# A change to a kernel

A Trainium2 kernel in Tile. Each change is traced through the code before it is run; then its result is given, and at the end why.

## The inputs

From the reference program:

~~~python
D_MODEL = 1024
BATCH = 1
SEQ = 1024
DEPTH = 1
EPS = 1e-5
D_SSD = D_MODEL
SSD_HEAD_DIM = 64
SSD_HEADS = D_SSD // SSD_HEAD_DIM
SSD_GROUPS = 2
SSD_HEADS_PER_GROUP = SSD_HEADS // SSD_GROUPS
SSD_STATE = 128
CONV_WIDTH = 4
CHUNK = 128
D_XBC = D_SSD + 2 * SSD_GROUPS * SSD_STATE
D_ATTN = D_MODEL
ATTN_HEADS = 8
ATTN_QK_DIM = 64
ATTN_V_DIM = D_ATTN // ATTN_HEADS
D_QK = ATTN_HEADS * 2 * ATTN_QK_DIM
Q_BLOCK = 128
D_MIX = D_SSD + D_ATTN
SPLITS = [D_SSD,
          D_SSD + D_XBC,
          D_SSD + D_XBC + SSD_HEADS,
          D_SSD + D_XBC + SSD_HEADS + D_QK,
          D_SSD + D_XBC + SSD_HEADS + 2 * D_QK,
          D_SSD + D_XBC + SSD_HEADS + 2 * D_QK + D_ATTN]
D_IN_PROJ = SPLITS[-1] + D_ATTN
kernel_name = 'hybrid_ssd_diffattn_block'
_drawn_inputs = setup_inputs
def setup_inputs(seed: int = 0) -> dict:
    key = jax.random.key(seed)
    ks = jax.random.split(key, 18)
    f32 = jnp.float32
    x = jax.random.normal(ks[0], (BATCH, SEQ, D_MODEL), f32)
    norm_gain = 1.0 + 0.02 * jax.random.normal(ks[1], (DEPTH, D_MODEL), f32)
    w_in = jax.random.normal(ks[2], (DEPTH, D_MODEL, D_IN_PROJ), f32) * D_MODEL ** -0.5
    conv_w = jax.random.normal(ks[3], (DEPTH, CONV_WIDTH, D_XBC), f32) * CONV_WIDTH ** -0.5
    conv_b = 0.02 * jax.random.normal(ks[4], (DEPTH, D_XBC), f32)
    u = jax.random.uniform(ks[5], (DEPTH, SSD_HEADS), f32)
    dt0 = jnp.exp(u * (math.log(0.1) - math.log(0.001)) + math.log(0.001))
    dt_bias = dt0 + jnp.log(-jnp.expm1(-dt0))
    a_log = jnp.log(jax.random.uniform(ks[6], (DEPTH, SSD_HEADS), f32, 1.0, 16.0))
    d_skip = 1.0 + 0.1 * jax.random.normal(ks[7], (DEPTH, SSD_HEADS), f32)
    ssd_norm_gain = 1.0 + 0.02 * jax.random.normal(ks[8], (DEPTH, D_SSD), f32)
    lambda_q1 = 0.1 * jax.random.normal(ks[9], (DEPTH, ATTN_QK_DIM), f32)
    lambda_k1 = 0.1 * jax.random.normal(ks[10], (DEPTH, ATTN_QK_DIM), f32)
    lambda_q2 = 0.1 * jax.random.normal(ks[11], (DEPTH, ATTN_QK_DIM), f32)
    lambda_k2 = 0.1 * jax.random.normal(ks[12], (DEPTH, ATTN_QK_DIM), f32)
    subln_gain = 1.0 + 0.02 * jax.random.normal(ks[13], (DEPTH, ATTN_V_DIM), f32)
    w_out = jax.random.normal(ks[14], (DEPTH, D_MIX, D_MODEL), f32) * D_MIX ** -0.5
    final_norm_gain = 1.0 + 0.02 * jax.random.normal(ks[15], (D_MODEL,), f32)
    return {'x': x, 'norm_gain': norm_gain, 'w_in': w_in, 'conv_w': conv_w,
            'conv_b': conv_b, 'dt_bias': dt_bias, 'a_log': a_log, 'd_skip': d_skip,
            'ssd_norm_gain': ssd_norm_gain, 'lambda_q1': lambda_q1,
            'lambda_k1': lambda_k1, 'lambda_q2': lambda_q2, 'lambda_k2': lambda_k2,
            'subln_gain': subln_gain, 'w_out': w_out, 'final_norm_gain': final_norm_gain}
def setup_inputs(seed=0):
    import zlib
    import numpy as np
    out = dict(_drawn_inputs(seed))
    spreads = {}
    factors = {'conv_b': 3.783,
     'ssd_norm_gain': 21.381,
     'lambda_q1': 35.295,
     'lambda_k1': 51.372,
     'lambda_k2': 29.048,
     'subln_gain': 39.536,
     'final_norm_gain': 8.181,
     'lambda_q2': 8.0}
    for name, (base, spread) in spreads.items():
        noise = np.random.default_rng([zlib.crc32(name.encode()), seed]).standard_normal(out[name].shape)
        drawn = base * np.exp(spread * noise) if base else spread * noise
        out[name] = __import__('jax').numpy.asarray(drawn.astype(out[name].dtype))
    for name, factor in factors.items():
        out[name] = (out[name] * factor).astype(out[name].dtype)
    return out
~~~

## The kernel

This version passes the check below. Parts that the changes do not touch are left out, as marked.

~~~python
from contextlib import ExitStack
import concourse.bass as bass
import concourse.tile as tile
from concourse import mybir
from concourse._compat import with_exitstack
from concourse.masks import make_identity
F32 = mybir.dt.float32
F32R = mybir.dt.float32r
BF16 = mybir.dt.bfloat16
AF = mybir.ActivationFunctionType
ALU = mybir.AluOpType
AX = mybir.AxisListType
P = 128
S = 1024
D = 1024
NT = S // P
ND = D // P
HALF = 512
EPS = 1e-5
HEADS = 8
DT_COLS = slice(2560, 2576)
B_Z, B_XBC, B_Q, B_K, B_V, B_ZA = 0, 8, 20, 28, 36, 44
N_ROWS = 77
MASKED = -1.0e30
LAMBDA_INIT = 0.8 - 0.6
LN_1024 = 6.931471805599453
SQ_MAX = 3.4028234663852886e38 * 2.0**-24
O_MAX = 1.9e19
# ... lines 29 to 39 left out
):
    nc = tc.nc
    V, A, G, T = nc.vector, nc.scalar, nc.gpsimd, nc.tensor
    dma = nc.sync.dma_start
    const = ctx.enter_context(tc.tile_pool(name="const", bufs=1))
    big = ctx.enter_context(tc.tile_pool(name="big", bufs=1))
    sm = ctx.enter_context(tc.tile_pool(name="sm", bufs=4))
    psum = ctx.enter_context(tc.tile_pool(name="psum", bufs=1, space=bass.MemoryType.PSUM))
    dram = ctx.enter_context(tc.tile_pool(name="dram", bufs=1, space=bass.MemoryType.DRAM))
    def big_tile(tag, bufs, shape, dt=F32, name=None):
        return big.tile(shape, dt, tag=tag, bufs=bufs, name=name or tag)
    def tA(shape, dt=F32, name="tA"):
        return big_tile("A", 4, shape, dt, name)
    def tB(shape, dt=F32, name="tB"):
        return big_tile("B", 3, shape, dt, name)
    def tG(shape, dt=F32, name="tG"):
        return big_tile("G", 13, shape, dt, name)
    def tH(shape, dt=F32, name="tH"):
        return big_tile("H", 5, shape, dt, name)
    def tK(shape, dt=F32, name="tK"):
        return big_tile("K", 4, shape, dt, name)
    def tRaw(name="raw"):
        return big_tile("raw", 2, [P, ND, P], F32, name)
    def ps_mm():
        return psum.tile([P, HALF], F32, tag="mm", bufs=2, name="mm")
    ps_pool = [None]
    def ps_s():
        return ps_pool[0].tile([P, S], F32, tag="S", bufs=2, name="S")
    def ps_1():
        return ps_pool[0].tile([P, HALF], F32, tag="S1", bufs=4, name="S1")
    def ps_t():
        return psum.tile([P, HALF], F32, tag="tp", bufs=1, name="tp")
    def ps_o():
        return psum.tile([P, HALF], F32, tag="o", bufs=1, name="o")
    def bcast(ap, n):
        return bass.AP(ap.tensor, ap.offset, [[0, P], [1, n]])
    xf = x.flatten_outer_dims()
    of = out.flatten_outer_dims()
    w_out2 = w_out.flatten_outer_dims()
    tt_d = {
        (k0, k1): [dram.tile([k1 - k0, P, HALF], F32, name=f"tt_d{k0}_{n}") for n in range(2)]
        for k0, k1 in ((0, 4), (4, 8), (8, 12), (12, 15), (15, 16))
    }
    def tt_of(k, t):
        (k0, _), tiles = next((ks, v) for ks, v in tt_d.items() if ks[0] <= k < ks[1])
        return tiles[t // 4], k - k0
    acs_d = dram.tile([P, P], F32, name="acs_d")
    def load_raw(blocks, name):
        raws = []
        for n, b in enumerate(blocks):
            raw = tRaw(f"raw_{name}{n}")
            dma(raw, w_blocks[b])
            raws.append(raw)
        return raws
    ident = const.tile([P, P], F32, name="ident")
# ... lines 95 to 104 left out
    raw_bc0 = [tA([P, ND, P], name=f"raw_bc0{n}") for n in range(2)]
    for n, raw in enumerate(raw_bc0):
# ... lines 107 to 109 left out
    vecs = const.tile([P, 3, 16], F32, name="vecs")
    dma(vecs, bass.AP(vectors.tensor, vectors.offset, [[0, P], [16, 3], [1, 16]]))
    lams = tK([P, 6, 64], name="lams")
    dma(lams[:, 0:4, :], bass.AP(vectors.tensor, vectors.offset + 48, [[0, P], [64, 4], [1, 64]]))
    half_pow = const.tile([P, 8], F32, name="half_pow")
    V.memset(half_pow, -0.5)
    junk = const.tile([P, P], BF16, name="junk")
    pp = ps_o()
    T.transpose(pp[:, :P], prow, ident)
    cwb = const.tile([P, 60], F32, name="cwb")
    ng = const.tile([P, 8], F32, name="ng")
    A.activation(ng, pp[:, 60:68], AF.Copy)
    A.activation(cwb, pp[:, 0:60], AF.Copy, scale=0.5)
    sg = const.tile([P, 8], F32, name="sg")
    A.activation(sg, pp[:, 68:76], AF.Copy, scale=0.5)
    g8 = const.tile([P, 1], F32, name="g8")
    A.activation(g8, pp[:, 76:77], AF.Copy, scale=0.5 * (1.0 - LAMBDA_INIT))
    ps_pool[0] = tc.tile_pool(name="psum_ssd", bufs=1, space=bass.MemoryType.PSUM)
    phase = ExitStack()
    ps_pool[0] = phase.enter_context(ps_pool[0])
    uh = [big_tile("u", 4, [P, ND, HALF], F32R, f"uh{n}") for n in range(2)]
    ul = [big_tile("u", 4, [P, ND, HALF], F32R, f"ul{n}") for n in range(2)]
    def rsqrt_mean(ss, n, scale, name):
        m = sm.tile([P, n], F32, tag=f"ms{n}", name=f"m_{name}")
        G.tensor_scalar(m, ss, scale, EPS, ALU.mult, ALU.add)
        r = sm.tile([P, n], F32, tag=f"rs{n}", name=f"r_{name}")
        G.tensor_tensor(r, m, half_pow[:, :n], ALU.pow)
        return r
    for half in range(2):
        for t in range(4 * half, 4 * half + 4):
            ss = sm.tile([P, 1], F32, tag="ss1", name=f"ssx{t}")
            A.activation(tH([P, D], BF16, "sqx"), x_t[t], AF.Square, accum_out=ss)
            r = rsqrt_mean(ss, 1, 1.0 / D, f"x{t}")
            V.tensor_scalar(x_t[t], x_t[t], r, None, ALU.mult)
        for d in range(ND):
            pt = ps_t() if d == 4 else ps_o() if d == 5 else ps_1()
            for t in range(4):
                T.transpose(pt[:, t * P : (t + 1) * P], x_t[4 * half + t][:, d * P : (d + 1) * P], ident)
            A.activation(uh[half][:, d, :], pt, AF.Copy, scale=ng[:, d : d + 1])
            V.scalar_tensor_tensor(
                ul[half][:, d, :], pt, ng[:, d : d + 1], uh[half][:, d, :].bitcast(F32), op0=ALU.mult, op1=ALU.subtract
            )
    def load_w(b0, b1, name, raws=None):
        hi = big_tile("whi", 2, [P, ND, 2 * P], F32R, f"hi_{name}")
        lo = big_tile("wlo", 2, [P, ND, 2 * P], F32R, f"lo_{name}")
        for n, raw in enumerate(raws or load_raw((b0, b1), name)):
            cut = slice(n * P, (n + 1) * P)
            A.activation(hi[:, :, cut], raw, AF.Copy)
            V.tensor_tensor(lo[:, :, cut], raw, hi[:, :, cut].bitcast(F32), ALU.subtract)
        return hi, lo
    def proj_ch(w, n, half, ps):
        hi, lo = w
        cut = slice(n * P, (n + 1) * P)
        for d in range(ND):
            T.matmul(ps, hi[:, d, cut], uh[half][:, d, :], start=(d == 0), stop=False)
            T.matmul(ps, hi[:, d, cut], ul[half][:, d, :], start=False, stop=False)
            T.matmul(ps, lo[:, d, cut], uh[half][:, d, :], start=False, stop=(d == ND - 1))
    def proj_tok(w, t, ps):
        hi, lo = w
        half, cut = t // 4, slice((t % 4) * P, (t % 4 + 1) * P)
        for d in range(ND):
            T.matmul(ps, uh[half][:, d, cut], hi[:, d, :], start=(d == 0), stop=False)
            T.matmul(ps, uh[half][:, d, cut], lo[:, d, :], start=False, stop=False)
            T.matmul(ps, ul[half][:, d, cut], hi[:, d, :], start=False, stop=(d == ND - 1))
    tri = const.tile([P, P], F32, name="tri")
    G.memset(tri, 1.0)
# ... lines 176 to 178 left out
    nega = const.tile([P, 16], F32, name="nega")
    A.activation(nega, vecs[:, 1, :], AF.Exp)
    V.tensor_scalar(nega, nega, -1.0, None, ALU.mult)
    def const_tile(name):
        return const.tile([P, NT, 16], F32, name=name)
    def heads_bc(ap):
        return ap.unsqueeze(1).to_broadcast([P, NT, 16])
    dts, acs, ea, dec, cd = (const_tile(n) for n in ("dts", "acs", "ea", "dec", "cd"))
    def flat(ap):
        return ap.rearrange("p t h -> p (t h)")
    dtmp = tH([P, 4, NT, 16], name="dtmp")
    dtv, dta, dtb, dtc = (dtmp[:, n] for n in range(4))
    def find_dt():
        V.scalar_tensor_tensor(dta, dtv, -1.0, dtv, op0=ALU.mult, op1=ALU.min)
        A.activation(dta, dta, AF.Exp)
        V.tensor_scalar(dtb, dta, 2.0, None, ALU.add)
        V.reciprocal(dtb, dtb)
        V.tensor_tensor(dta, dta, dtb, ALU.mult)
        V.tensor_tensor(dtb, dta, dta, ALU.mult)
        V.tensor_scalar(dtc, dtb, 1.0 / 17.0, None, ALU.mult)
        for k in range(7, 0, -1):
            V.scalar_tensor_tensor(dtc, dtc, 1.0 / (2 * k + 1), dtb, op0=ALU.add, op1=ALU.mult)
        V.scalar_tensor_tensor(dtc, dtc, 1.0, dta, op0=ALU.add, op1=ALU.mult)
        V.tensor_scalar(dtv, dtv, 0.0, None, ALU.max)
        V.scalar_tensor_tensor(dts, dtc, 2.0, dtv, op0=ALU.mult, op1=ALU.add)
        V.tensor_tensor(dta, dts, heads_bc(nega), ALU.mult)
        ones = tK([P, P], name="ones")
        V.memset(ones, 1.0)
        pac = ps_1()
        T.matmul(pac[:, 0:P], tri, dta.rearrange("p t h -> p (t h)"), start=True, stop=True)
        T.matmul(pac[:, P : 2 * P], ones, dta.rearrange("p t h -> p (t h)"), start=True, stop=True)
        V.tensor_copy(flat(acs), pac[:, 0:P])
        V.tensor_tensor(flat(dec), pac[:, P : 2 * P], flat(acs), ALU.subtract)
        A.activation(flat(dec), flat(dec), AF.Exp)
        V.tensor_tensor(dec, dec, dts, ALU.mult)
        A.activation(flat(ea), flat(acs), AF.Exp)
        A.activation(flat(cd), pac[:, P : 2 * P], AF.Exp)
        pat = ps_1()
        T.transpose(pat[:, :P], flat(acs), ident)
        acsT = tH([P, P], name="acsT")
        V.tensor_copy(acsT, pat[:, :P])
        dma(acs_d, acsT)
    def conv_proj(w, n, j, half, raw, acc):
        ps = ps_mm()
        proj_ch(w, n, half, ps)
        cut = slice(half * HALF, (half + 1) * HALF)
        A.activation(raw[:, cut], ps, AF.Copy)
        A.activation(acc[:, cut], ps, AF.Identity, bias=cwb[:, 48 + j : 49 + j], scale=cwb[:, 36 + j : 37 + j])
    def conv_taps(j, raw, acc):
        for k in range(1, 4):
            c = 12 * (3 - k) + j
            V.scalar_tensor_tensor(
                acc[:, k:S], raw[:, 0 : S - k], cwb[:, c : c + 1], acc[:, k:S], op0=ALU.mult, op1=ALU.add
            )
        res = tG([P, S], name=f"cv{j}")
        A.activation(raw, acc, AF.Tanh)
        V.scalar_tensor_tensor(res, raw, 1.0, acc, op0=ALU.add, op1=ALU.mult)
        return res
    def conv(w, n, j):
        raw, acc = tB([P, S], name=f"cr{j}"), tB([P, S], name=f"ca{j}")
        for half in range(2):
            conv_proj(w, n, j, half, raw, acc)
        return conv_taps(j, raw, acc)
    def conv_first(w):
        two = [(make([P, S], name=f"cr{j}"), make([P, S], name=f"ca{j}")) for j, make in ((8, tB), (10, tA))]
        for half in range(2):
            for n in range(2):
                conv_proj(w, n, 8 + 2 * n, half, *two[n])
        return [conv_taps(8 + 2 * n, *two[n]) for n in range(2)]
    def h8(ap):
        return ap.unsqueeze(2).to_broadcast([P, 8, 64])
    def v8(ap):
        return ap.rearrange("p (h c) -> p h c", h=8)
    def proj_gate(w, q, z):
        ps = ps_mm()
        for b in range(2):
            proj_tok(w, 2 * q + b, ps[:, b * 256 : (b + 1) * 256])
        psv = ps.rearrange("p (b c) -> p b c", b=2)
        A.activation(z, psv, AF.Tanh, scale=0.5)
        V.scalar_tensor_tensor(z, z, 1.0, psv, op0=ALU.add, op1=ALU.mult)
    def proj_gate_half(w, half, name):
        z = tG([P, 4, 256], name=name)
        for a in range(2):
            proj_gate(w, 2 * half + a, z[:, 2 * a : 2 * a + 2, :])
        return z
    D3 = [(0, 3), (3, 6), (6, 8)]
    NZ = 2 * P + 16
    w_z0 = []
    for d0, d1 in D3:
        hi, lo = (tG([P, d1 - d0, NZ], F32R, f"wz_{n}{d0}") for n in ("hi", "lo"))
        for n, raw in enumerate(raw_z0 + [wdt_raw]):
            cut = slice(n * P, min(NZ, (n + 1) * P))
            if n == 1:
                V.tensor_copy(hi[:, :, cut], raw[:, d0:d1, :])
            else:
                A.activation(hi[:, :, cut], raw[:, d0:d1, :], AF.Copy)
            G.tensor_tensor(lo[:, :, cut], raw[:, d0:d1, :], hi[:, :, cut].bitcast(F32), ALU.subtract)
        w_z0 += [(hi[:, d, :], lo[:, d, :]) for d in range(d1 - d0)]
    def proj_first(half):
        z = tG([P, 4, 256], name=f"z00{half}")
        for t in range(4):
            ps = ps_mm()[:, :NZ]
            cut = slice(t * P, (t + 1) * P)
            for d in range(ND):
                hi, lo = w_z0[d]
                T.matmul(ps, uh[half][:, d, cut], hi, start=(d == 0), stop=False)
                T.matmul(ps, uh[half][:, d, cut], lo, start=False, stop=False)
                T.matmul(ps, ul[half][:, d, cut], hi, start=False, stop=(d == ND - 1))
            A.activation(z[:, t, :], ps[:, :256], AF.Tanh, scale=0.5)
            V.scalar_tensor_tensor(z[:, t, :], z[:, t, :], 1.0, ps[:, :256], op0=ALU.add, op1=ALU.mult)
            V.tensor_tensor(dtv[:, 4 * half + t, :], ps[:, 256:NZ], vecs[:, 0, :], ALU.add)
        return z
    def ssd_group(g):
        hs = slice(8 * g, 8 * g + 8)
        w = load_w(B_XBC + 8 + g, B_XBC + 10 + g, f"bc{g}", raw_bc0 if g == 0 else None)
        if g == 0:
            bT, cT = conv_first(w)
        else:
            bT, cT = conv(w, 0, 8 + g), conv(w, 1, 10 + g)
        b_s = tG([P, NT, P], name=f"b_s{g}")
        cbm = tG([P, NT, P], name=f"cbm{g}")
        for q in range(2):
            pt, po = ps_t(), ps_o()
            for t in range(4):
                cut, cc = slice(t * P, (t + 1) * P), slice((4 * q + t) * P, (4 * q + t + 1) * P)
                T.transpose(pt[:, cut], bT[:, cc], ident)
                T.matmul(po[:, cut], bT[:, cc], cT[:, cc], start=True, stop=True)
            A.activation(b_s[:, 4 * q : 4 * q + 4, :], pt.rearrange("p (t c) -> p t c", t=4), AF.Copy)
            V.tensor_tensor(
                cbm[:, 4 * q : 4 * q + 4, :],
# ... lines 309 to 313 left out
        for k in range(2):
            w = load_w(B_XBC + 4 * g + 2 * k, B_XBC + 4 * g + 2 * k + 1, f"xs{g}{k}")
            for n in range(2):
                xsT.append(conv(w, n, 4 * g + 2 * k + n))
        if g == 0:
            z0 = z_first
        else:
            zw = load_w(B_Z + 4 * g, B_Z + 4 * g + 1, f"z{g}0")
            z0 = [proj_gate_half(zw, half, f"z{g}0{half}") for half in range(2)]
        zw = load_w(B_Z + 4 * g + 2, B_Z + 4 * g + 3, f"z{g}1")
        z1 = {}
        def gate_tok(t, y):
            if t in (0, 2):
                pair = tK([P, 2, 256], name=f"z{g}1{t}")
                proj_gate(zw, t // 2, pair)
                z1.update({t + k: pair[:, k, :] for k in range(2)})
            for k, z in enumerate((z0[t // 4][:, t % 4, :], z1[t])):
                cut = slice(k * 256, (k + 1) * 256)
                V.tensor_tensor(y[:, cut], y[:, cut], z, ALU.mult)
            ss = sm.tile([P, 1], F32, tag="ss1", name=f"ssy{g}{t}")
            tT = tH([P, 4, P], name=f"tT{g}{t}")
            A.activation(tT.rearrange("p k c -> p (k c)"), y, AF.Square, accum_out=ss)
            r = rsqrt_mean(ss, 1, 1.0 / (4 * HALF), f"y{g}{t}")
            A.activation(y, y, AF.Copy, scale=r)
            po = ps_o()
            for k in range(4):
                T.transpose(po[:, k * P : (k + 1) * P], y[:, k * P : (k + 1) * P], ident)
            for k in range(4):
                A.activation(
                    tT[:, k, :], po[:, k * P : (k + 1) * P], AF.Copy, scale=sg[:, 4 * g + k : 4 * g + k + 1]
                )
            td = tt_of(4 * g, t)[0]
            dma(td[:, :, (t % 4) * P : (t % 4 + 1) * P].rearrange("k p s -> p k s"), tT)
        st = None
        for t in range(NT):
# ... lines 349 to 374 left out
            if t > 0:
                pyo = ps_1()
                T.matmul(pyo, cT[:, tc_], st, start=True, stop=True)
            if t < NT - 1:
                V.tensor_tensor(v8(xx[:, 1, :]), v8(pt), h8(dec[:, t, hs]), ALU.mult)
                pst = ps_1()
                T.matmul(pst, b_s[:, t, :], xx[:, 1, :], start=True, stop=True)
                st_new = tK([P, HALF], name=f"st{g}{t}")
                if t == 0:
                    A.activation(st_new, pst, AF.Copy)
                else:
                    G.tensor_tensor(v8(st_new), v8(st), h8(cd[:, t, hs]), ALU.mult)
                    V.tensor_tensor(st_new, st_new, pst, ALU.add)
            V.tensor_tensor(y, y, pyd, ALU.add)
            if t > 0:
                tmp = tH([P, HALF], name=f"yo{g}{t}")
                V.tensor_tensor(v8(tmp), v8(pyo), h8(ea[:, t, hs]), ALU.mult)
                G.tensor_tensor(y, y, tmp, ALU.add)
            if t < NT - 1:
                st = st_new
            if t == 3:
                z1_late = proj_gate_half(zw, 1, f"z{g}11")
                z1.update({4 + k: z1_late[:, k, :] for k in range(4)})
            if t > 0:
                gate_tok(t - 1, y_last)
            y_last = y
        gate_tok(NT - 1, y_last)
    z_first = [proj_first(half) for half in range(2)]
    find_dt()
    for g in range(2):
        ssd_group(g)
    phase.close()
    ps_pool[0] = ctx.enter_context(tc.tile_pool(name="psum_att", bufs=1, space=bass.MemoryType.PSUM))
    dist = tG([P, S], name="dist")
    G.iota(dist, pattern=[[1, S]], base=-(S - P), channel_multiplier=-1, allow_small_or_imprecise_dtypes=True)
    G.affine_select(
        out=dist, in_=dist, compare_op=ALU.is_ge, fill=MASKED, base=S - P, pattern=[[-1, S]], channel_multiplier=1
    )
    V.tensor_tensor(lams[:, 4:6, :], lams[:, 0:2, :], lams[:, 2:4, :], ALU.mult)
    ls = const.tile([P, 2], F32, name="ls")
    V.tensor_reduce(ls, lams[:, 4:6, :], AX.X, ALU.add)
    A.activation(ls, ls, AF.Exp)
    neglam = const.tile([P, 1], F32, name="neglam")
    V.tensor_tensor(neglam, ls[:, 1:2], ls[:, 0:1], ALU.subtract)
    V.tensor_scalar(neglam, neglam, -LAMBDA_INIT, None, ALU.add)
    def proj_qk(h):
        w = load_w(B_Q + h, B_K + h, f"qk{h}")
        scale = 0.125 * 2.0 ** (h + 1)
        qs, ks = [], []
        for half in range(2):
            pq = ps_mm()
            proj_ch(w, 0, half, pq)
            qm = [tG([P, 2, HALF], F32R, name=f"q{h}{half}{m}") for m in range(2)]
            for m in range(2):
                rows, other = slice(64 * m, 64 * m + 64), slice(64 - 64 * m, 128 - 64 * m)
                A.activation(qm[m][rows, 0, :], pq[rows, :], AF.Copy, scale=scale)
                V.scalar_tensor_tensor(
                    qm[m][rows, 1, :], pq[rows, :], scale, qm[m][rows, 0, :].bitcast(F32), op0=ALU.mult, op1=ALU.subtract
# ... lines 433 to 444 left out
    def proj_v(p):
        w = load_w(B_V + 2 * p, B_V + 2 * p + 1, f"v{p}")
        vs = []
        for half in range(2):
            v = tG([P, 4, 256], name=f"v{p}{half}")
            for a in range(2):
                ps = ps_mm()
                for b in range(2):
                    proj_tok(w, 4 * half + 2 * a + b, ps[:, b * 256 : (b + 1) * 256])
                A.activation(v[:, 2 * a : 2 * a + 2, :], ps.rearrange("p (b c) -> p b c", b=2), AF.Copy)
            vs.append(v)
        return vs
    def attend(h, half, qkc, vs):
# ... lines 458 to 461 left out
        sums = sm.tile([P, 2, 4], F32, tag="sums", name=f"sums{h}{half}")
        for ii in range(4):
# ... lines 464 to 466 left out
            small = sm.tile([P, 6], F32, tag="small", name=f"small{h}{i}")
# ... lines 468 to 533 left out
        ss = sm.tile([P, 4], F32, tag="ss4", name=f"sso{h}{half}")
# ... lines 535 to 542 left out
        inv = sm.tile([P, 4], F32, tag="inv", name=f"inv{h}{half}")
        V.reciprocal(inv, sums[:, 0, :])
        V.scalar_tensor_tensor(ss, ss, 2.0 * SQ_MAX, inv, op0=ALU.min, op1=ALU.mult)
        V.tensor_tensor(ss, ss, inv, ALU.mult)
        keep = sm.tile([P, 4], F32, tag="keep", name=f"keep{h}{half}")
        V.scalar_tensor_tensor(keep, ss, SQ_MAX, inv, op0=ALU.is_lt, op1=ALU.mult)
        V.tensor_scalar(ss, ss, SQ_MAX, None, ALU.min)
        r = rsqrt_mean(ss, 4, 2.0**24 / P, f"o{h}{half}")
        V.tensor_tensor(r, r, keep, ALU.mult)
        yield oc, r
    def gate(h, half, normed, z):
        vcut = slice((h % 2) * P, (h % 2 + 1) * P)
        oc, r = normed
        tt = tH([P, HALF], name=f"t{h}{half}")
        for ii in range(4):
            cut = slice(ii * P, (ii + 1) * P)
            V.scalar_tensor_tensor(
                tt[:, cut], oc[:, cut], r[:, ii : ii + 1], z[:, ii, vcut], op0=ALU.mult, op1=ALU.mult
            )
        pt = ps_t()
        for ii in range(4):
            cut = slice(ii * P, (ii + 1) * P)
            T.transpose(pt[:, cut], tt[:, cut], ident)
        tT = tH([P, HALF], name=f"tTa{h}{half}")
        A.activation(tT, pt, AF.Copy, scale=g8)
        td, k = tt_of(8 + h, 4 * half)
        A.dma_start(td[k], tT)
        if h == HEADS - 1 and half == 1:
            with tc.issue_after(s2_found):
                for q in range(2):
                    cut = slice(q * 256, (q + 1) * 256)
                    V.scalar_tensor_tensor(
                        s2[q, 4][:, 3, :], pt[:, cut], g8, s3_last[0][:, cut], op0=ALU.mult, op1=ALU.subtract
                    )
    NB = 8
    t_d = {n: dram.tile([NB, P, HALF] if n == 3 else [NB, 2, P, HALF], F32, name=f"t_d{n}") for n in (1, 2, 3, 4)}
    s3_d = dram.tile([NB, P, HALF], F32, name="s3_d")
    def w_quarter(kh, nh):
        src = w_out2[kh * D : (kh + 1) * D, nh * HALF : (nh + 1) * HALF]
        return src.rearrange("(a p) c -> a p c", p=P)
    def pin(ins):
        return tc.keep_in_program_order(ins)
    def sums_t(k):
        b11, b12, b21, b22 = (tK([P, HALF], name=f"b{i}{j}{k}") for i in range(1, 3) for j in range(1, 3))
        for raw, i, j in ((b22, 1, 1), (b12, 0, 1), (b11, 0, 0), (b21, 1, 0)):
            pin(dma(raw, w_quarter(i, j)[k]))
        yield
        def split(n, b):
            hi = tH([P, HALF], F32R, f"t{n}h{k}")
            A.activation(hi, b, AF.Copy)
            dma(t_d[n][k, 1], hi.bitcast(F32))
            V.tensor_tensor(b.bitcast(F32R), b, hi.bitcast(F32), ALU.subtract)
            dma(t_d[n][k, 0], b)
        t1, t2, t3, t4 = b22, b11, b12, b21
        pin(V.tensor_tensor(t3, t1, t3, ALU.subtract))
        dma(t_d[3][k], t3)
        V.tensor_tensor(t2, t3, t2, ALU.add)
        yield
        pin(V.tensor_tensor(t4, t4, t2, ALU.subtract))
        V.tensor_tensor(t1, t1, t2, ALU.subtract)
        yield
        split(2, t2)
        yield
        split(4, t4)
        split(1, t1)
        yield
    def sums_s(k):
        a11, a21 = ([tK([P, HALF], name=f"a{i}1{k + n}") for n in range(2)] for i in range(1, 3))
        for half, raws in enumerate((a11, a21)):
            for n, raw in enumerate(raws):
                td, j = tt_of(k + n, 4 * half)
                pin(dma(raw, td[j]))
        yield
        pin(V.tensor_tensor(a11[0], a11[0], a21[0], ALU.subtract))
        dma(s3_d[k], a11[0])
        V.tensor_tensor(a11[1], a11[1], a21[1], ALU.subtract)
        dma(s3_d[k + 1], a11[1])
        yield
    sums = [sums_t(k) for k in range(NB)] + [sums_s(k) for k in range(0, NB, 2)]
    def next_sums():
        if sums:
            try:
                next(sums[0])
            except StopIteration:
                sums.pop(0)
                next_sums()
    def raw_tile(shape, dt=F32, name=None):
        return big_tile("raw", 2, shape, dt, name)
    queued = []
    def dma_next(dst, src):
        if queued and queued[0] is not None:
            with tc.issue_after(queued[0]):
                queued[0] = dma(dst, src).ins
        else:
            ins = dma(dst, src).ins
            if queued:
                queued[0] = ins
    def b_tiles(name):
        return [big_tile("u", 4, [P, NB, HALF], F32R, f"{name}_{n}") for n in ("hi", "lo")]
    def prep_b(name, src, makers):
        hi, lo = b_tiles(name)
        k = 0
        for make, n in makers:
            raw = make([P, n, HALF], name=f"r{name}{k}")
            dma_next(raw, src[k : k + n].rearrange("a p c -> p a c"))
            cut = slice(k, k + n)
            A.activation(hi[:, cut, :], raw, AF.Copy)
            V.tensor_tensor(lo[:, cut, :], raw, hi[:, cut, :].bitcast(F32), ALU.subtract)
            k += n
        return hi, lo
    def load_b(name, parts):
        hi, lo = b_tiles(name)
        for k in range(0, NB, 2):
            for n, part in ((1, hi), (0, lo)):
                dma_next(part[:, k : k + 2, :].bitcast(F32), parts[k : k + 2, n].rearrange("a p c -> p a c"))
        return hi, lo
    def load_a(raw, th, kh, q, k0, n):
        k = k0
        while k < k0 + n:
            (b0, b1), tiles = next((ks, v) for ks, v in tt_d.items() if ks[0] <= 8 * kh + k < ks[1])
            e = min(k0 + n, b1 - 8 * kh)
            src = tiles[th][8 * kh + k - b0 : 8 * kh + e - b0, :, q * 256 : (q + 1) * 256]
            dma_next(raw[:, k - k0 : e - k0, :], src.rearrange("k p s -> p k s"))
            k = e
    def prep_a(name, q, cuts, piece):
        hi = big_tile("whi", 2, [P, NB, 256], F32R, f"{name}h{q}")
        lo = big_tile("wlo", 2, [P, NB, 256], F32R, f"{name}l{q}")
        for k0, k1 in zip(cuts, cuts[1:]):
            raw = piece(q, k0, k1 - k0)
            cut = slice(k0, k1)
            A.activation(hi[:, cut, :], raw, AF.Copy)
            V.tensor_tensor(lo[:, cut, :], raw, hi[:, cut, :].bitcast(F32), ALU.subtract)
        return hi, lo
    BY2, BY4, BY4_LAST = (0, 2, 4, 6, 8), (0, 4, 8), (0, 4, 7, 8)
    def piece_of(th, kh, make):
        def piece(q, k0, n):
            raw = make([P, n, 256], name=f"ra{th}{kh}{q}{k0}")
            load_a(raw, th, kh, q, k0, n)
            return raw
        return piece
    def load_s3(raw, q, k0, n):
        dma_next(raw, s3_d[k0 : k0 + n, :, q * 256 : (q + 1) * 256].rearrange("k p s -> p k s"))
    def piece_s3(q, k0, n):
        raw = tK([P, n, 256], name=f"s3{q}{k0}")
        load_s3(raw, q, k0, n)
        return raw
    s2, s3_last = {}, []
    def find_s2():
        s3_last.append(tH([P, HALF], name="s3_last"))
        dma(s3_last[0], s3_d[NB - 1])
        for q in range(2):
            for k0, n in ((0, 4), (4, 3)):
                raw = s2[q, k0] = tA([P, 4, 256], name=f"s2{q}{k0}")
                load_a(raw[:, :n, :], 1, 1, q, k0, n)
                sub = (raw_tile if (q, k0) == (1, 4) else tB)([P, n, 256], name=f"s3b{q}{k0}")
                load_s3(sub, q, k0, n)
                found = V.tensor_tensor(raw[:, :n, :], raw[:, :n, :], sub, ALU.subtract)
        return found.ins
    def piece_s2(q, k0, n):
        return s2[q, k0 // 4 * 4][:, k0 % 4 : k0 % 4 + n, :]
    def piece_s1(q, k0, n):
        raw = piece_of(0, 0, tB)(q, k0, n)
        V.tensor_tensor(raw, raw, s2[q, k0], ALU.add)
        return raw
    def piece_s4(q, k0, n):
        raw = piece_of(0, 1, tB)(q, k0, n)
        V.tensor_tensor(raw, raw, s2[q, k0], ALU.subtract)
        return raw
    def product(a, b, pieces=((0, HALF),)):
        (bh, bl) = b
        for i in range(4):
            th, tl = a[i // 2]
            cut = slice((i % 2) * P, (i % 2 + 1) * P)
            for c0, c1 in pieces if i == 3 else ((0, HALF),):
                ps = ps_mm()
                for k in range(NB):
                    T.matmul(ps[:, c0:c1], th[:, k, cut], bh[:, k, c0:c1], start=(k == 0), stop=False)
                    T.matmul(ps[:, c0:c1], th[:, k, cut], bl[:, k, c0:c1], start=False, stop=False)
                    T.matmul(ps[:, c0:c1], tl[:, k, cut], bh[:, k, c0:c1], start=False, stop=(k == NB - 1))
                yield i, c0, c1, ps[:, c0:c1]
    waiting = []
    def run(h, half, qkc, vs, at):
        unit = attend(h, half, qkc, vs)
        for n in range(4):
            next(unit)
            next_sums()
            if n in at and waiting:
                gate(*waiting.pop(0))
        return next(unit)
    for p in range(HEADS // 2):
        h = 2 * p
        qkc = proj_qk(h)
        vs = proj_v(p)
        even = []
        for half in range(2):
            even.append(run(h, half, qkc, vs, (1,)))
        zw = load_w(B_ZA + 2 * p, B_ZA + 2 * p + 1, f"za{p}")
        last = p == HEADS // 2 - 1
        zs = [proj_gate_half(zw, half, f"za{p}{half}") for half in range(1 if last else 2)]
        qkc = proj_qk(h + 1)
        if last:
            zs.append(proj_gate_half(zw, 1, f"za{p}1"))
        waiting += [(h, half, even[half], zs[half]) for half in range(2)]
        if last:
            with tc.high_priority(-2000):
                b1 = prep_b("b11", w_quarter(0, 0), [(raw_tile, 2)] * 4)
                a1 = [prep_a("a11", q, BY2, piece_of(0, 0, tK)) for q in range(2)]
                b7 = prep_b("t3", t_d[3], [(raw_tile, 2)] * 4)
        for half in range(2):
            at = (2,) if last and half else (2, 3)
            waiting.append((h + 1, half, run(h + 1, half, qkc, vs, at), zs[half]))
    while len(waiting) > 1:
        gate(*waiting.pop(0))
    p1 = [tG([P, 2, HALF], name=f"p1{q}") for q in range(2)]
    for i, _, _, ps in product(a1, b1):
        A.activation(p1[i // 2][:, i % 2, :], ps, AF.Copy)
    a7 = [prep_a("s3", q, BY2, piece_s3) for q in range(2)]
    p7 = [tG([P, 2, HALF], name=f"p7{q}") for q in range(2)]
    for i, _, _, ps in product(a7, b7):
        A.activation(p7[i // 2][:, i % 2, :], ps, AF.Copy)
    b2 = prep_b("b21", w_quarter(1, 0), [(raw_tile, 2)] * 4)
    a2 = [prep_a("a12", q, BY2, piece_of(0, 1, tK)) for q in range(2)]
    b_raws = [(raw_tile, 2), (tK, 1), (tK, 1)] * 2
    xts = []
    for t in range(NT):
        xts.append(tG([P, 2, HALF], name=f"xr{t}"))
        dma(xts[t].rearrange("p n c -> p (n c)"), xf[t * P : (t + 1) * P, :])
    queued.append(None)
    s2_found = find_s2()
    gate(*waiting.pop(0))
    ssf = sm.tile([P, NT, 4], F32, tag="ssf", bufs=1, name="ssf")
    ss = [ssf[:, t, :] for t in range(NT)]
    seen = [0] * NT
    def add(t, n, what, c0=0, c1=HALF):
        xt = xts[t][:, n, c0:c1]
        V.tensor_tensor(xt, xt, what, ALU.add)
    def end_row(t, n, c0=0, c1=HALF):
        xt, k = xts[t][:, n, c0:c1], seen[t]
        seen[t] += 1
        A.activation(tH([P, c1 - c0], BF16, "sqf"), xt, AF.Square, accum_out=ss[t][:, k : k + 1])
        if k == 0:
            V.tensor_scalar(ss[t][:, 0:1], ss[t][:, 0:1], 1.0 / D, EPS, ALU.mult, ALU.add)
        else:
            V.scalar_tensor_tensor(
                ss[t][:, 0:1], ss[t][:, k : k + 1], 1.0 / D, ss[t][:, 0:1], op0=ALU.mult, op1=ALU.add
            )
        if t == NT - 1:
            V.tensor_tensor(xt, xt, fg[:, n * HALF + c0 : n * HALF + c1], ALU.mult)
    def finish(t):
        r = sm.tile([P, 1], F32, tag="rs1", name=f"r_f{t}")
        G.tensor_tensor(r, ss[t][:, 0:1], half_pow[:, :1], ALU.pow)
        for n in range(2):
            xt = xts[t][:, n, :]
            if t < NT - 1:
                V.scalar_tensor_tensor(xt, xt, r, fg[:, n * HALF : (n + 1) * HALF], op0=ALU.mult, op1=ALU.mult)
            elif n == 0:
                V.tensor_scalar(xt, xt, r, None, ALU.mult)
            else:
                A.activation(xt, xt, AF.Copy, scale=r)
            dma(of[t * P : (t + 1) * P, n * HALF : (n + 1) * HALF], xt)
    for i, _, _, ps in product(a2, b2):
        add(i, 0, ps)
        add(i, 0, p1[i // 2][:, i % 2, :])
        end_row(i, 0)
    b6 = load_b("t2", t_d[2])
    a6 = [prep_a("s2", q, BY4_LAST, piece_s2) for q in range(2)]
    for i, _, _, ps in product(a6, b6):
        u = p1[i // 2][:, i % 2, :]
        V.tensor_tensor(u, u, ps, ALU.add)
        add(i, 1, u)
        V.tensor_tensor(u, u, p7[i // 2][:, i % 2, :], ALU.add)
        add(4 + i, 1, u)
        add(4 + i, 0, u)
    fg = tG([P, D], name="fg")
    dma_next(fg, bass.AP(vectors.tensor, vectors.offset + 304, [[0, P], [1, D]]))
    a5 = [prep_a("s1", 0, BY4, piece_s1)]
    b5 = load_b("t1", t_d[1])
    a5.append(prep_a("s1", 1, BY4, piece_s1))
    for i, _, _, ps in product(a5, b5):
        add(i, 1, ps)
        add(4 + i, 1, ps)
        end_row(4 + i, 1)
    b3 = prep_b("b22", w_quarter(1, 1), b_raws)
    a3 = [prep_a("s4", q, BY4, piece_s4) for q in range(2)]
    for i, _, _, ps in product(a3, b3):
        add(i, 1, ps)
        end_row(i, 1)
        finish(i)
    a4 = [prep_a("a22", 0, BY4, piece_of(1, 1, tB))]
    b4 = load_b("t4", t_d[4])
    a4.append(prep_a("a22", 1, BY4, piece_of(1, 1, tB)))
    for i, c0, c1, ps in product(a4, b4, ((0, 256), (256, HALF))):
        add(4 + i, 0, ps, c0, c1)
        end_row(4 + i, 0, c0, c1)
        if c1 == HALF:
            finish(4 + i)
_OUTS = [((1, 1024, 1024), 'float32')]
def kernel(**inputs):
    import numpy as _np
    import concourse.bacc as _bacc
    import concourse.tile as _tile
# ... lines 844 to 848 left out
    packed = {
        "x": inputs["x"],
        "w_blocks": cols.reshape(ND, P, -1, P).transpose(2, 1, 0, 3),
        "w_dt": w_in[:, DT_COLS].reshape(ND, P, 16).transpose(1, 0, 2),
        "w_out": inputs["w_out"],
        "rows": _np.concatenate(
# ... lines 855 to 866 left out
    for name, a in packed.items():
        a = _np.ascontiguousarray(a)
        arrays[f"in_{name}_dram"] = a
        args.append(nc.dram_tensor(f"in_{name}_dram", a.shape, _mybir.dt.from_np(a.dtype), kind="ExternalInput").ap())
    for i, (shape, dtype) in enumerate(_OUTS):
        dt = _mybir.dt.from_np(_np.dtype(dtype))
        args.append(nc.dram_tensor(f"out_{i}_dram", shape, dt, kind="ExternalOutput").ap())
# ... lines 874 to 879 left out
~~~

## The check

Each version is built for the chip and then run in the instruction-level simulator with its race detector on. The run must end, and the outputs must be finite and agree with the reference within bounds. A version can fail by a data race, a semaphore race, a deadlock, NaN or inf, wrong values, a read of memory that it has not written, or a refusal by the build. The simulator fills memory that was never written with NaN and refuses most reads of bytes that still belong to an earlier tile. Tile gives a tile its slot at its first write; tiles of one tag take their slots in the order in which the code first writes them, while other ready work may be reordered; a deadlock over slots is found when the kernel is built.

## Change 1, to the kernel above

~~~diff
--- before.py
+++ after.py
@@ -135,7 +135,7 @@
         r = sm.tile([P, n], F32, tag=f"rs{n}", name=f"r_{name}")
         G.tensor_tensor(r, m, half_pow[:, :n], ALU.pow)
         return r
-    for half in range(2):
+    def norm(half):
         for t in range(4 * half, 4 * half + 4):
             ss = sm.tile([P, 1], F32, tag="ss1", name=f"ssx{t}")
             A.activation(tH([P, D], BF16, "sqx"), x_t[t], AF.Square, accum_out=ss)
@@ -149,6 +149,7 @@
             V.scalar_tensor_tensor(
                 ul[half][:, d, :], pt, ng[:, d : d + 1], uh[half][:, d, :].bitcast(F32), op0=ALU.mult, op1=ALU.subtract
             )
+    norm(0)
     def load_w(b0, b1, name, raws=None):
         hi = big_tile("whi", 2, [P, ND, 2 * P], F32R, f"hi_{name}")
         lo = big_tile("wlo", 2, [P, ND, 2 * P], F32R, f"lo_{name}")
@@ -239,12 +240,10 @@
         for half in range(2):
             conv_proj(w, n, j, half, raw, acc)
         return conv_taps(j, raw, acc)
-    def conv_first(w):
-        two = [(make([P, S], name=f"cr{j}"), make([P, S], name=f"ca{j}")) for j, make in ((8, tB), (10, tA))]
-        for half in range(2):
-            for n in range(2):
-                conv_proj(w, n, 8 + 2 * n, half, *two[n])
-        return [conv_taps(8 + 2 * n, *two[n]) for n in range(2)]
+    def conv_first():
+        for n in range(2):
+            conv_proj(w_bc0, n, 8 + 2 * n, 1, *bc0[n])
+        return [conv_taps(8 + 2 * n, *bc0[n]) for n in range(2)]
     def h8(ap):
         return ap.unsqueeze(2).to_broadcast([P, 8, 64])
     def v8(ap):
@@ -276,24 +275,34 @@
         w_z0 += [(hi[:, d, :], lo[:, d, :]) for d in range(d1 - d0)]
     def proj_first(half):
         z = tG([P, 4, 256], name=f"z00{half}")
-        for t in range(4):
-            ps = ps_mm()[:, :NZ]
-            cut = slice(t * P, (t + 1) * P)
+        for t0 in (0, 2):
+            two = [(t, (ps_1() if t0 else ps_mm())[:, :NZ]) for t in (t0, t0 + 1)]
             for d in range(ND):
                 hi, lo = w_z0[d]
-                T.matmul(ps, uh[half][:, d, cut], hi, start=(d == 0), stop=False)
-                T.matmul(ps, uh[half][:, d, cut], lo, start=False, stop=False)
-                T.matmul(ps, ul[half][:, d, cut], hi, start=False, stop=(d == ND - 1))
-            A.activation(z[:, t, :], ps[:, :256], AF.Tanh, scale=0.5)
-            V.scalar_tensor_tensor(z[:, t, :], z[:, t, :], 1.0, ps[:, :256], op0=ALU.add, op1=ALU.mult)
-            V.tensor_tensor(dtv[:, 4 * half + t, :], ps[:, 256:NZ], vecs[:, 0, :], ALU.add)
+                for t, ps in two:
+                    cut = slice(t * P, (t + 1) * P)
+                    T.matmul(ps, uh[half][:, d, cut], hi, start=(d == 0), stop=False)
+                    T.matmul(ps, uh[half][:, d, cut], lo, start=False, stop=False)
+                    T.matmul(ps, ul[half][:, d, cut], hi, start=False, stop=(d == ND - 1))
+            for t, ps in two:
+                A.activation(z[:, t, :], ps[:, :256], AF.Tanh, scale=0.5)
+                V.scalar_tensor_tensor(z[:, t, :], z[:, t, :], 1.0, ps[:, :256], op0=ALU.add, op1=ALU.mult)
+                V.tensor_tensor(dtv[:, 4 * half + t, :], ps[:, 256:NZ], vecs[:, 0, :], ALU.add)
         return z
+    z_first = [proj_first(0)]
+    w_bc0 = load_w(B_XBC + 8, B_XBC + 10, "bc0", raw_bc0)
+    bc0 = [(make([P, S], name=f"cr{j}"), make([P, S], name=f"ca{j}")) for j, make in ((8, tB), (10, tA))]
+    conv_proj(w_bc0, 0, 8, 0, *bc0[0])
+    norm(1)
+    conv_proj(w_bc0, 1, 10, 0, *bc0[1])
+    z_first.append(proj_first(1))
+    find_dt()
     def ssd_group(g):
         hs = slice(8 * g, 8 * g + 8)
-        w = load_w(B_XBC + 8 + g, B_XBC + 10 + g, f"bc{g}", raw_bc0 if g == 0 else None)
         if g == 0:
-            bT, cT = conv_first(w)
+            bT, cT = conv_first()
         else:
+            w = load_w(B_XBC + 8 + g, B_XBC + 10 + g, f"bc{g}")
             bT, cT = conv(w, 0, 8 + g), conv(w, 1, 10 + g)
         b_s = tG([P, NT, P], name=f"b_s{g}")
         cbm = tG([P, NT, P], name=f"cbm{g}")
@@ -399,8 +408,6 @@
                 gate_tok(t - 1, y_last)
             y_last = y
         gate_tok(NT - 1, y_last)
-    z_first = [proj_first(half) for half in range(2)]
-    find_dt()
     for g in range(2):
         ssd_group(g)
     phase.close()
@@ -567,6 +574,12 @@
         A.activation(tT, pt, AF.Copy, scale=g8)
         td, k = tt_of(8 + h, 4 * half)
         A.dma_start(td[k], tT)
+        if h == HEADS - 1 and half == 0:
+            hi, lo = a2[0]
+            A.activation(hi[:, NB - 1, :], pt[:, 0:256], AF.Copy, scale=g8)
+            V.scalar_tensor_tensor(
+                lo[:, NB - 1, :], pt[:, 0:256], g8, hi[:, NB - 1, :].bitcast(F32), op0=ALU.mult, op1=ALU.subtract
+            )
         if h == HEADS - 1 and half == 1:
             with tc.issue_after(s2_found):
                 for q in range(2):
@@ -606,19 +619,19 @@
         split(4, t4)
         split(1, t1)
         yield
-    def sums_s(k):
-        a11, a21 = ([tK([P, HALF], name=f"a{i}1{k + n}") for n in range(2)] for i in range(1, 3))
-        for half, raws in enumerate((a11, a21)):
-            for n, raw in enumerate(raws):
-                td, j = tt_of(k + n, 4 * half)
-                pin(dma(raw, td[j]))
+    def sums_s():
+        for k in range(0, NB, 2):
+            a11, a21 = ([tK([P, HALF], name=f"a{i}1{k + n}") for n in range(2)] for i in range(1, 3))
+            for half, raws in enumerate((a11, a21)):
+                for n, raw in enumerate(raws):
+                    td, j = tt_of(k + n, 4 * half)
+                    pin(dma(raw, td[j]))
+            yield
+            for n in range(2):
+                V.tensor_tensor(a11[n], a11[n], a21[n], ALU.subtract)
+                dma(s3_d[k + n], a11[n])
         yield
-        pin(V.tensor_tensor(a11[0], a11[0], a21[0], ALU.subtract))
-        dma(s3_d[k], a11[0])
-        V.tensor_tensor(a11[1], a11[1], a21[1], ALU.subtract)
-        dma(s3_d[k + 1], a11[1])
-        yield
-    sums = [sums_t(k) for k in range(NB)] + [sums_s(k) for k in range(0, NB, 2)]
+    sums = [sums_t(k) for k in range(NB)] + [sums_s()]
     def next_sums():
         if sums:
             try:
@@ -708,9 +721,9 @@
         raw = piece_of(0, 1, tB)(q, k0, n)
         V.tensor_tensor(raw, raw, s2[q, k0], ALU.subtract)
         return raw
-    def product(a, b, pieces=((0, HALF),)):
+    def product(a, b, tiles=range(4), pieces=((0, HALF),)):
         (bh, bl) = b
-        for i in range(4):
+        for i in tiles:
             th, tl = a[i // 2]
             cut = slice((i % 2) * P, (i % 2 + 1) * P)
             for c0, c1 in pieces if i == 3 else ((0, HALF),):
@@ -720,12 +733,13 @@
                     T.matmul(ps[:, c0:c1], th[:, k, cut], bl[:, k, c0:c1], start=False, stop=False)
                     T.matmul(ps[:, c0:c1], tl[:, k, cut], bh[:, k, c0:c1], start=False, stop=(k == NB - 1))
                 yield i, c0, c1, ps[:, c0:c1]
-    waiting = []
+    waiting, a2 = [], []
     def run(h, half, qkc, vs, at):
         unit = attend(h, half, qkc, vs)
         for n in range(4):
             next(unit)
-            next_sums()
+            if h % 2 == 0 or half == 0 or (h, n) == (HEADS - 3, 0):
+                next_sums()
             if n in at and waiting:
                 gate(*waiting.pop(0))
         return next(unit)
@@ -748,28 +762,30 @@
                 b1 = prep_b("b11", w_quarter(0, 0), [(raw_tile, 2)] * 4)
                 a1 = [prep_a("a11", q, BY2, piece_of(0, 0, tK)) for q in range(2)]
                 b7 = prep_b("t3", t_d[3], [(raw_tile, 2)] * 4)
+                p1 = [tG([P, 2, HALF], name=f"p1{q}") for q in range(2)]
+                for i, _, _, ps in product(a1, b1):
+                    A.activation(p1[i // 2][:, i % 2, :], ps, AF.Copy)
+                a7 = [prep_a("s3", q, BY2, piece_s3) for q in range(2)]
+                p7 = [tG([P, 2, HALF], name=f"p7{q}") for q in range(2)]
+                for i, _, _, ps in product(a7, b7, (0, 1)):
+                    A.activation(p7[i // 2][:, i % 2, :], ps, AF.Copy)
+                b2 = prep_b("b21", w_quarter(1, 0), [(raw_tile, 2)] * 4)
+                a2.append(prep_a("a12", 0, (0, 2, 4, 6, 7), piece_of(0, 1, tK)))
         for half in range(2):
             at = (2,) if last and half else (2, 3)
             waiting.append((h + 1, half, run(h + 1, half, qkc, vs, at), zs[half]))
     while len(waiting) > 1:
         gate(*waiting.pop(0))
-    p1 = [tG([P, 2, HALF], name=f"p1{q}") for q in range(2)]
-    for i, _, _, ps in product(a1, b1):
-        A.activation(p1[i // 2][:, i % 2, :], ps, AF.Copy)
-    a7 = [prep_a("s3", q, BY2, piece_s3) for q in range(2)]
-    p7 = [tG([P, 2, HALF], name=f"p7{q}") for q in range(2)]
-    for i, _, _, ps in product(a7, b7):
-        A.activation(p7[i // 2][:, i % 2, :], ps, AF.Copy)
-    b2 = prep_b("b21", w_quarter(1, 0), [(raw_tile, 2)] * 4)
-    a2 = [prep_a("a12", q, BY2, piece_of(0, 1, tK)) for q in range(2)]
     b_raws = [(raw_tile, 2), (tK, 1), (tK, 1)] * 2
-    xts = []
-    for t in range(NT):
-        xts.append(tG([P, 2, HALF], name=f"xr{t}"))
-        dma(xts[t].rearrange("p n c -> p (n c)"), xf[t * P : (t + 1) * P, :])
+    xts = [tG([P, 2, HALF], name=f"xr{t}") for t in range(NT)]
+    def load_x(t0):
+        for t in range(t0, t0 + 4):
+            dma_next(xts[t].rearrange("p n c -> p (n c)"), xf[t * P : (t + 1) * P, :])
     queued.append(None)
+    load_x(0)
     s2_found = find_s2()
     gate(*waiting.pop(0))
+    squares = ps_o()
     ssf = sm.tile([P, NT, 4], F32, tag="ssf", bufs=1, name="ssf")
     ss = [ssf[:, t, :] for t in range(NT)]
     seen = [0] * NT
@@ -779,7 +795,7 @@
     def end_row(t, n, c0=0, c1=HALF):
         xt, k = xts[t][:, n, c0:c1], seen[t]
         seen[t] += 1
-        A.activation(tH([P, c1 - c0], BF16, "sqf"), xt, AF.Square, accum_out=ss[t][:, k : k + 1])
+        A.activation(squares[:, : c1 - c0], xt, AF.Square, accum_out=ss[t][:, k : k + 1])
         if k == 0:
             V.tensor_scalar(ss[t][:, 0:1], ss[t][:, 0:1], 1.0 / D, EPS, ALU.mult, ALU.add)
         else:
@@ -800,11 +816,18 @@
             else:
                 A.activation(xt, xt, AF.Copy, scale=r)
             dma(of[t * P : (t + 1) * P, n * HALF : (n + 1) * HALF], xt)
-    for i, _, _, ps in product(a2, b2):
-        add(i, 0, ps)
-        add(i, 0, p1[i // 2][:, i % 2, :])
-        end_row(i, 0)
+    def end_p2(tiles):
+        for i, _, _, ps in product(a2, b2, tiles):
+            add(i, 0, ps)
+            add(i, 0, p1[i // 2][:, i % 2, :])
+            end_row(i, 0)
+    end_p2((0, 1))
+    for i, _, _, ps in product(a7, b7, (2, 3)):
+        A.activation(p7[i // 2][:, i % 2, :], ps, AF.Copy)
+    a2.append(prep_a("a12", 1, BY2, piece_of(0, 1, tK)))
     b6 = load_b("t2", t_d[2])
+    load_x(4)
+    end_p2((2, 3))
     a6 = [prep_a("s2", q, BY4_LAST, piece_s2) for q in range(2)]
     for i, _, _, ps in product(a6, b6):
         u = p1[i // 2][:, i % 2, :]
@@ -831,7 +854,7 @@
     a4 = [prep_a("a22", 0, BY4, piece_of(1, 1, tB))]
     b4 = load_b("t4", t_d[4])
     a4.append(prep_a("a22", 1, BY4, piece_of(1, 1, tB)))
-    for i, c0, c1, ps in product(a4, b4, ((0, 256), (256, HALF))):
+    for i, c0, c1, ps in product(a4, b4, pieces=((0, 256), (256, HALF))):
         add(4 + i, 0, ps, c0, c1)
         end_row(4 + i, 0, c0, c1)
         if c1 == HALF:
~~~

### Trace

1. The diff, hunk by hunk.
 - `norm(half)` replaces the loop; `norm(0)` runs at once. Tags ss1, H, S1, tp, o, and through `rsqrt_mean` ms1 and rs1.
 - `conv_first()` keeps only half 1 and uses `w_bc0`, `bc0`.
 - `proj_first` takes tokens in pairs, from `ps_mm` or `ps_1`. `bc0` moves up, ahead of the second `proj_first` and `find_dt`; `norm(1)` moves down, behind `proj_first(0)` and the first `conv_proj`.
 - `ssd_group` loads bc weights for g = 1 only.
 - `gate` for h = 7, half 0 writes row 7 of `a2[0]`.
 - `sums_s` becomes one generator, and `run` calls `next_sums` less often.
 - `product` gains `tiles`. p1, a7, half of p7, b2 and `a2[0]` move into the `last` block, before head 7 is attended.
 - `load_x` splits the x loads. `squares` is a PSUM tile of tag o.
 - `end_p2` splits product 2. Tiles 2 and 3 of p7, and `a2[1]`, come after its first part. The last `product` call names `pieces`.

2. Does any moved read in the head miss its writer? `proj_first(0)` reads `uh[0]` and `ul[0]`, filled by `norm(0)`. `conv_proj(w_bc0, 0, 8, 0, ...)` and `conv_proj(w_bc0, 1, 10, 0, ...)` read half 0 only. `norm(1)` precedes `proj_first(1)` and the half 1 calls in `conv_first`. Together they write columns 0:512 and 512:1024 of all four raw/acc tiles before `conv_taps`. `dtv` gets rows 0..3 and then 4..7 before `find_dt`. The data order closes this.

3. PSUM in the head: mm 2 banks, tp 1, o 1 and S1 4 make 8. In `proj_first`, t0 = 0 takes two mm tiles and t0 = 2 takes two S1 tiles. Each output has 272 fp32 columns, 1088 bytes, inside a 2 KiB bank. The two interleaved groups lie in different banks, so one group's start flag, which by the Trainium skill's PSUM page clears the whole bank on the written quadrants, cannot clear the other's bits. The tag of `x_t` is in left-out lines, so its slot pressure is not counted.

4. Is `s3_d` complete before a7 reads it? `sums_t` has five yields, and eight of them take calls 1 to 40. `sums_s` has four yields in its loop and one at the end, calls 41 to 45. Calls made before the `last` block: for p = 0, 1, 2, the even head gives 8 and the odd head's half 0 gives 4, so 36. `(h, n) == (HEADS - 3, 0)` adds one in half 1 of head 5, total 37. Head 6 gives 8, total 45. Call 45 runs the k = 6 subtraction and both stores, so rows 0..7 of `s3_d` are written. `t_d[3]` is finished by call 40. The count closes exactly.

5. The whi and wlo tags, two slots each: `a1[0]`, `a1[1]`, then `a7[0]`, `a7[1]`, then `a2[0]`. `product(a7, b7, (0, 1))` reads only `a[0]`, so `a7[0]` can be released for `a2[0]`. `a7[1]` waits for tiles (2, 3), which follow `end_p2((0, 1))`; that one needs only `a2[0]` and b2. `a2[1]` then takes the slot of `a2[0]`, whose last reader is `end_p2((0, 1))`. Tag u, four slots: b1 and b7 fill it, b2 replaces b1, b6 replaces b7 after tiles (2, 3). No cycle appears in these two tags.

6. Row 7 of `a2[0]`: the cuts (0, 2, 4, 6, 7) leave row 7 out, and `gate` for h = 7, half 0 fills hi and lo from `pt[:, 0:256]` with `g8`. The list `a2` is filled in the `last` block, and (7, 0) enters `waiting` only after `run(7, 0, ...)`, so `a2[0]` exists. The destination is SBUF and the source PSUM, legal for ScalarE and VectorE. Token columns 0:256 match q = 0, th = 0.

7. Who writes rows 0..6 of `a2[0]`? `piece_of(0, 1, tK)` calls `load_a` with th = 0, kh = 1. Piece (0, 2) reads mix rows 8 and 9, (2, 4) reads 10 and 11, (4, 6) reads 12 and 13, and (6, 7) reads row 14. Row 8 + h is written by `A.dma_start(td[k], tT)` in `gate(h, ...)`, with half 0 going to `tiles[0]`. So piece (6, 7) needs `gate(6, 0)`.

8. Has `gate(6, 0)` been traced by then? For p = 0, `waiting` gets (0,0) and (0,1). `run(1, 0)` pops both at n = 2 and 3, then (1,0) is appended. `run(1, 1)` pops it and (1,1) is appended. For p = 1, `run(2, 0, ..., (1,))` pops (1,1), and `run(2, 1)` finds nothing. p = 2 goes the same way and leaves (5,1). For p = 3, `run(6, 0)` pops (5,1), and `waiting` is empty after head 6. Then `waiting += [(h, half, even[half], zs[half]) ...]` adds (6,0) and (6,1), and the `last` block follows at once. The earliest pop of (6,0) is `run(7, 0, ..., (2, 3))` at n = 2, after the block.

9. Could something else supply that row? Row 14 lies in the DRAM tiles of key (12, 15), index 14 - 12 = 2. Index 0 was written by `gate(4, 0)` and index 1 by `gate(5, 0)`. Index 2 of `tiles[0]` has one writer, `gate(6, 0)`. `prep_a` is a plain function, so its load is traced immediately. `tc.high_priority(-2000)` changes scheduling priority, while dependencies follow the traced order: the load has no earlier write to wait for, and the later store must wait behind that read. The load therefore fetches 128 x 256 fp32 never written. In the earlier version, `a2` was prepared after `while len(waiting) > 1`, with head 6 stored.

10. What follows from the bytes? They are NaN-filled in the simulator; if no check stopped the load, they would pass to `raw` and `a2[0]` row 6, and enter product 2 and output rows of tiles 0 and 1. Nothing rewrites row 6 of `a2[0]`. The store of `gate(6, 0)` also now waits behind a load that needs the slot of `a7[0]`, and p1 and p7 take G slots while head 7's tiles live. The G and H use in `proj_qk` and `attend` is partly left out, so a slot cycle is possible but not shown.

11. The tail: `squares` takes tag o after the last printed `ps_o` user and is written by ScalarE as fp32, at most 512 columns. `load_x(4)` precedes the first `add(4 + i, ...)`. `p7[1]` is filled before the a6 product reads it. `a2[1]` covers rows 0..7 after `gate(7, 0)` has been traced.

12. Weighing: the load of mix row 14 before its only writer is certain on every schedule and comes before any output. A slot deadlock at build is only possible. The forecast is a read of memory never written, which would otherwise surface as NaN.

Verdict before the run: it reads memory that it has not written, or goes out of bounds (chance of passing: 6 in 100).

### Result

The version produced NaN or inf.

~~~text
NonfiniteError: tt_d12_0_75 has 32768 nan elements, 100%
~~~

## Trying a fix

Step 9, prepared by steps 7 and 8, already found it: `tt_d12_0_75` is `tiles[0]` of key (12, 15), and 32768 is 128 x 256, the row 14 slice of cut (6, 7). That row's load must follow `gate(6, 0)`; the other rows may stay early.

~~~diff
--- before.py
+++ after.py
@@ -771,5 +771,5 @@
                     A.activation(p7[i // 2][:, i % 2, :], ps, AF.Copy)
                 b2 = prep_b("b21", w_quarter(1, 0), [(raw_tile, 2)] * 4)
-                a2.append(prep_a("a12", 0, (0, 2, 4, 6, 7), piece_of(0, 1, tK)))
+                a2.append(prep_a("a12", 0, (0, 2, 4, 6), piece_of(0, 1, tK)))
         for half in range(2):
             at = (2,) if last and half else (2, 3)
@@ -777,4 +777,8 @@
     while len(waiting) > 1:
         gate(*waiting.pop(0))
+    hi, lo = a2[0]
+    raw = piece_of(0, 1, tK)(0, 6, 1)
+    A.activation(hi[:, 6:7, :], raw, AF.Copy)
+    V.tensor_tensor(lo[:, 6:7, :], raw, hi[:, 6:7, :].bitcast(F32), ALU.subtract)
     b_raws = [(raw_tile, 2), (tK, 1), (tK, 1)] * 2
     xts = [tG([P, 2, HALF], name=f"xr{t}") for t in range(NT)]
~~~

Cuts (0, 2, 4, 6) read mix rows 8 to 13, all stored before head 6 ends. Row 14 is now loaded after `gate(6, 0)` and fills row 6 of `a2[0]` before product 2; `gate(7, 0)` fills row 7. The late load holds one K slot and no PSUM bank. The main risk left is a slot deadlock in G, whi or tp, since `p1`, `p7[0]` and `a2[0]` now overlap head 7 and part of `attend` is left out. Chance of passing: 72 in 100.

The patched version passed the check.

The run confirms that the rows left in the block have their writers and that no slot deadlock arises, which the printed code alone could not show, since part of `attend` is left out. The load of row 14 now follows its store: the patch cures the fault. It gives up the early load and conversion of that row, which could also follow `run(7, 0)`. The patched version was not run on a chip.

## Why change 1 failed

Traced order decides: Tile derives dependencies from the accesses traced so far, so a load traced before the only store of its bytes has no write to wait for, and that store must instead follow the load. Before the change, `a2` was prepared after `while len(waiting) > 1`, which protected it. A chip would be harmed too: by the code, old DRAM bytes would enter product 2.

The trace in hindsight. Steps 7 to 9 decided it, and they hold. The run reports the fault as NaN, the form in which step 12 said it "would otherwise surface".
One false step. Step 10: "a load that needs the slot of `a7[0]`". The load writes `raw`, a `tK` tile; with four K slots and four pieces of `a2[0]`, its slot comes free when the last piece of `a7[1]` has been converted. The slot of `a7[0]` is needed by the hi and lo writes.
The recount in step 4 holds: 36 + 1 + 8 = 45.
Step 10's doubt about a G or H slot cycle rested on left-out lines. The patched version builds with p1 and p7 still in the block, so it has no such deadlock; the failing one also built and ran.

To carry over. When a load from a DRAM scratch tile is moved earlier past a queue of deferred calls such as `waiting`, list for each row it reads the call that pops its writer, and check that this call is traced first.
